# Hybrid attention block with a 32-expert top-four mixture of experts

A Trainium2 kernel in Tile, and a series of changes to it. Each change is traced through the code, then its result is given.

The kernel computes layer norm, two attention branches and a gated merge, then routes each of 512 tokens to four of 32 experts. A Stream object loads weight chunks into a small set of raw slots in list order, and the functions hung on the steps of products and products64 put routing, gathers and transposes between the expert matmuls. Experts are worked through in turns with a capacity of 64 or 128 rows; most of them scatter weighted rows to the DRAM buffer Y, and the last two are added straight into PSUM tiles seeded from acc. Pools hand bytes and banks from one tile to the next by tag, mostly with one slot per tag, and the framework derives all waits from the accesses to each tile. Tokens beyond an expert's capacity are handled in a loop that runs only when n_over is above zero.

## The inputs

The reference program's inputs, by name, type and shape:

~~~text
x: float32 [1, 512, 1024]
ln0_g: float32 [1024]
ln0_b: float32 [1024]
w_in: float32 [1, 1024, 3584]
a_sink: float32 [1, 8]
b_q_norm: float32 [1, 64]
b_k_norm: float32 [1, 64]
w_branch_a: float32 [1, 512, 1024]
w_branch_b: float32 [1, 512, 1024]
w_out: float32 [1, 1024, 1024]
ln1_g: float32 [1, 1024]
ln1_b: float32 [1, 1024]
w_router: float32 [1, 1024, 32]
b_router: float32 [1, 32]
w_gate: float32 [1, 32, 1024, 1024]
b_gate: float32 [1, 32, 1024]
w_up: float32 [1, 32, 1024, 1024]
b_up: float32 [1, 32, 1024]
w_down: float32 [1, 32, 1024, 1024]
b_down: float32 [1, 32, 1024]
ln2_g: float32 [1, 1024]
ln2_b: float32 [1, 1024]
~~~

## The kernel

This version passes the check below. Parts that the changes do not touch are left out, as marked.

~~~python
import math
from contextlib import ExitStack
from itertools import chain
import concourse.bass as bass
import concourse.tile as tile
from concourse import mybir
from concourse._compat import with_exitstack
from concourse.bass import ds
F32 = mybir.dt.float32
F32R = mybir.dt.float32r
BF16 = mybir.dt.bfloat16
I32 = mybir.dt.int32
U32 = mybir.dt.uint32
AF = mybir.ActivationFunctionType
OP = mybir.AluOpType
AX = mybir.AxisListType
PSUM = bass.MemoryType.PSUM
DRAM = bass.MemoryType.DRAM
DM = 1024
T = 512
NT = T // 128
KT = DM // 128
HD = 64
NH = 8
NE = 32
ALPHA = 2.0 ** 0.25
SCALE = HD ** -0.5
SLOPES = [2.0 ** -(h + 1) for h in range(NH)]
LN_EPS = 1e-5
RMS_EPS = 1e-6
GLU_A = 1.702
GLU_MAX = GLU_A * 7.0 / (1.0 + math.exp(-GLU_A * 7.0))
BIG = 4096.0
NB = 24
C_ID, C_IE, C_KB, C_RK, C_CAP, C_P, C_PM, C_IH, C_PH, C_KC, C_END = 0, 128, 160, 192, 224, 256, 257, 259, 260, 261, 262
SMALL = {e: e in (1, 27, 30, 31) or 2 <= e <= 24 and e % 2 == 0 for e in range(NE)} | {"o": False}
CAP = [64 if SMALL[e] else 128 for e in range(NE)]
class Stream:
# ... lines 39 to 44 left out
    def slots(self, pool, n):
        self.free += [(pool, f"raw{len(self.free)}_{i}") for i in range(n)]
    def add(self, shape, load, halves):
        self.chunks.append([shape, load, None, None])
        return self.use(len(self.chunks) - 1, halves)
    def use(self, chunk, halves):
        first = len(self.halves)
        for n, (view, make) in enumerate(halves):
            self.halves.append((chunk, view, make, n == len(halves) - 1))
        return range(first, len(self.halves))
    def load(self):
        while self.loaded < min(len(self.chunks), self.known) and self.free:
            c = self.chunks[self.loaded]
            pool, tag = c[3] = self.free.pop(0)
            raw = pool.tile([128, 2048], F32, name=tag, bufs=1)
            c[2] = raw.rearrange("p (a b) -> p a b", b=c[0][1])
            c[1](c[2])
            self.loaded += 1
    def pump(self, at):
        self.load()
        while self.split < len(self.halves) and self.split <= min(at + self.look, self.limit):
# ... lines 66 to 82 left out
    def done(self, i):
        c, _, make, last = self.halves[i]
        if make is None and last:
            self.free.append(self.chunks[c][3])
            self.load()
    def get(self, i):
        self.pump(i)
        return self.live.pop(i)
def steps(g, n):
    for _ in range(n):
        next(g, None)
@with_exitstack
def hybrid_attention_moe(ctx: ExitStack, tc: tile.TileContext, x, ln0_g, ln0_b, w_in, a_sink, b_q_norm, b_k_norm,
# ... lines 96 to 102 left out
    def pool(name, **kw):
        p = tc.alloc_tile_pool(name=name, bufs=1, reuse_waits="tile", **kw)
        opened.append(p)
        return p
    def close(*pools):
        for p in pools:
            opened.remove(p)
            p.release()
    ctx.callback(lambda: close(*opened[::-1]))
    dram = ctx.enter_context(tc.tile_pool(name="dram", bufs=1, space=DRAM))
# ... lines 113 to 119 left out
    def hl(shape):
        def make():
            return tuple(wp.tile([128, 1024], F32R, name=n, bufs=4).rearrange("p (a b) -> p a b", b=shape[1])
                         for n in ("wh", "wl"))
        return make
    def split_to(h, l, src):
        nc.scalar.activation(h, src, AF.Copy)
        nc.vector.tensor_tensor(l, src, h.bitcast(F32), op=OP.subtract)
    def mm3(o, ah, al, bh, bl, start, stop, **kw):
        for i, (a, b) in enumerate(((ah, bh), (ah, bl), (al, bh))):
            nc.tensor.matmul(o, a, b, start=start and i == 0, stop=stop and i == 2, **kw)
    def run(g):
        for _ in g:
            pass
    con = keep.tile([128, C_END], F32, name="con")
    ident = con[:, C_ID:C_ID + 128]
    acc = keep.tile([128, NT, DM], F32, name="acc")
# ... lines 137 to 139 left out
    rows = hd.tile([128, T], F32, name="kp", bufs=2)[:32, :128]
    for i, v in enumerate((ln0_g, ln0_b, ln1_g[0], ln1_b[0])):
        nc.sync.dma_start(rows[8 * i:8 * i + 8], v.rearrange("(k p) -> k p", p=128))
    sink = hd.tile([128, 2, NH], F32, name="sink")
# ... lines 144 to 146 left out
        def load(raw):
            nc.sync.dma_start(raw, wi[:, :, c0:c0 + 256])
# ... lines 149 to 161 left out
        def load(raw, c=c):
            for i, w in enumerate((w_branch_a, w_branch_b)):
                nc.sync.dma_start(raw[:, 4 * i:4 * i + 4],
                                  w.rearrange("(k p) c -> p k c", p=128)[:, :, c * 256:c * 256 + 256])
# ... lines 166 to 172 left out
    def expert_at(e):
# ... lines 174 to 178 left out
        return turn_regs[e]
    def expert_chunks(w, e, ahead=False, behind=None):
        r = []
        for c in range(4):
            def load(raw, c=c):
                v = w[0, ds(expert_at(e), 1)]
                if SMALL[e]:
                    v = v[:, c // 2 * 512:c // 2 * 512 + 512].rearrange("a (p b) f -> (a p) b f", b=4)
                    v = v[:, c % 2 * 2:c % 2 * 2 + 2]
                elif e == 0 and w is not w_down:
                    v = v.rearrange("a (j p) f -> p (a j) f", p=128)[:, 2 * c:2 * c + 2]
                else:
                    v = v.rearrange("a (p j) f -> (a p) j f", j=8)[:, 2 * c:2 * c + 2]
                st.queue.dma_start(raw, v)
            halves = [(lambda q, i=i: q[:, i:i + 1], None if SMALL[e] else hl((1, DM))) for i in range(2)]
            if behind is not None:
                r += st.use(behind + c, halves)
            else:
                r += st.add((2, DM), load, [] if ahead else halves)
        return r
    def load_gb(raw):
        for i, v in enumerate((ln2_g, ln2_b)):
            nc.sync.dma_start(raw[:, i], v.to_broadcast([128, DM]))
    def load_rank(r, q):
        src = Y[r * T + q * 256:r * T + q * 256 + 256].rearrange("(a p) d -> p a d", p=128)
        return lambda raw: nc.sync.dma_start(raw, src)
    Y = dram.tile([4 * T, DM], F32, name="Y")
    HG, HU, HD_, h_rank = {}, {}, {}, {}
    for e in range(NE + 1):
        if e < NE:
            if e == 1:
                down0 = len(st.chunks)
                expert_chunks(w_down, 0, ahead=True)
                st.known = len(st.chunks)
            HG[e] = expert_chunks(w_gate, e)
            HU[e] = expert_chunks(w_up, e)
        if e > 0:
            HD_[e - 1] = expert_chunks(w_down, e - 1, behind=down0 if e == 1 else None)
        if e == NE - 1:
            before_y = len(st.chunks)
            h_g2 = st.add((2, DM), load_gb, [(lambda q: q, None)])[0]
            h_rank = {(r, q): st.add((2, DM), load_rank(r, q), [(lambda v: v, None)])[0]
                      for q in range(2) for r in range(4)}
    st.load()
    def rstd_of(r, var, s, eps):
        n = list(r.shape)
        v, q = (keep.tile([128, 32], F32, name=f"nt{i}", bufs=2)[:, :math.prod(n[1:])] for i in range(2))
        if len(n) == 3:
            v, q = (u.rearrange("p (a b) -> p a b", b=n[2]) for u in (v, q))
        nc.vector.tensor_scalar(v, var, s, eps, op0=OP.mult, op1=OP.add)
        nc.vector.reciprocal(r, v)
        nc.scalar.activation(r, r, AF.Sqrt)
        nc.vector.tensor_tensor(q, r, r, op=OP.mult)
        nc.vector.scalar_tensor_tensor(q, q, -0.5, v, op0=OP.mult, op1=OP.mult)
        nc.vector.scalar_tensor_tensor(r, q, 1.5, r, op0=OP.add, op1=OP.mult)
    def ln_stats(rows_, eps=LN_EPS, pool=keep):
        return ln_scale(row_stats(rows_, pool), eps, pool)
    def row_stats(rows_, pool=keep):
        n = len(rows_)
        bs = pool.tile([128, n, 2, 6], F32, name="bst", bufs=2 if pool is keep else 1)
        mv = pool.tile([128, n, 2], F32, name="mv", bufs=2 if pool is keep else 1)
# ... lines 240 to 244 left out
    def ln_scale(mv, eps=LN_EPS, pool=keep):
        n = mv.shape[1]
        r = pool.tile([128, 2, n], F32, name="rstd", bufs=2 if pool is keep else 1)
# ... lines 248 to 250 left out
    def table(f):
        r = keep.tile([128, 1], F32, name="table", bufs=2)
        nc.scalar.activation(r, con[:, :1], f)
    def two(a):
        return [a[:, :512], a[:, 512:]]
    hTH = h1.tile([128, KT, T], F32R, name="hTH")
    hTL = h1.tile([128, KT, T], F32R, name="hTL")
    identr = h1.tile([128, 128], F32R, name="identr")
    cols = hd.tile([128, 4, 8], F32, name="cols")
    cols1 = keep.tile([128, 2, 8], F32, name="cols1")
# ... lines 261 to 268 left out
    p = ps.tile([128, 32], F32, name="pp", bufs=2)
# ... lines 270 to 272 left out
    def h_turn(k):
        p = ps.tile([128, T], F32, name="s", bufs=3)
        for t in range(NT):
            nc.tensor.transpose(p[:, t * 128:(t + 1) * 128], acc[:, t, k * 128:(k + 1) * 128], ident)
        f = hd.tile([128, T], F32, name="P", bufs=4)
# ... lines 278 to 284 left out
    def proj_t(half, done):
        wh, wl = st.get(half)
        p = ps.tile([128, T], F32, name="pp", bufs=2)
# ... lines 288 to 293 left out
    def proj_k(halves, done, tag, bufs):
        p = [ps.tile([128, 2, 256], F32, name=tag, bufs=bufs) for _ in range(2)]
# ... lines 296 to 308 left out
    def halves64(g):
        return slice(64 * g, 64 * g + 64), slice(64 - 64 * g, 128 - 64 * g)
# ... lines 311 to 326 left out
    def att_scores(q, kk, pair, qb, banded, scale=None):
# ... lines 328 to 330 left out
        P, S, mx = [], [], hd.tile([128, 2], F32, name="mx", bufs=3)
        for i in range(2):
            h = 2 * pair + i
            s = ps.tile([128, T], F32, name="s", bufs=3)[:, :w]
# ... lines 335 to 337 left out
            e = hd.tile([128, T], F32, name="P", bufs=4)[:, :w]
# ... lines 339 to 346 left out
        nm = hd.tile([128, 2], F32, name="nm", bufs=3)
# ... lines 348 to 352 left out
        if banded:
            es = hd.tile([128, 2], F32, name="es", bufs=3)
            nc.vector.tensor_tensor(es, sink[:, 0, 2 * pair:2 * pair + 2], nm, op=OP.add)
        sm = hd.tile([128, 2], F32, name="sm", bufs=3)
# ... lines 357 to 369 left out
    def att_turn(banded, P, k0, k1, g):
        PT = []
        for i, e in enumerate(P):
            p = ps.tile([128, NT, 128], F32, name="pt", bufs=2)
            for b in range(k1 - k0):
                nc.tensor.transpose(p[:, b], e[:, b * 128:b * 128 + 128], ident)
            t = hd.tile([128, NT, 128], F32, name="PT", bufs=2)
# ... lines 377 to 382 left out
    def att_values(o, v, pair, PT, k0, k1, g):
        for b in range(k1 - k0):
            for i in range(2):
                nc.tensor.matmul(o[64 * i:64 * i + 64, pair], v[:, k0 + b, g * 64:g * 64 + 64], PT[i][:, b],
                                 start=b == 0, stop=b == k1 - k0 - 1)
    def attention(q, kk, v, oT, banded, prep=None, scale=None):
        units = [(qb, pair) for qb in range(NT) for pair in range(4)]
        S, U, po = {}, {}, None
        for n in range(len(units) + 2):
# ... lines 392 to 399 left out
            if n >= 2:
                ob, pair = units[n - 2]
                if pair == 0:
                    po = ps.tile([128, 4, 128], F32, name="o")
# ... lines 404 to 408 left out
    def gates(halves, name, g):
        for c, half in enumerate(halves):
            def done(p):
                t = hd.tile([128, T], F32, name=f"{name}{c}")
                nc.scalar.activation(t, p, AF.Copy)
                g.append(t)
            yield from proj_t(half, done)
    kvA = h1.tile([128, 4, DM], F32R, name="kk").rearrange("p a (b c) -> p (a b) c", c=T)[:, :4]
    vA = hd.tile([128, NT, 128], F32, name="v")
    qA = h1.tile([128, NH, T], F32R, name="qs")
    oAB = [acc[:, 2 * i:2 * i + 2].rearrange("p a (b c) -> p (a b) c", c=T) for i in range(2)]
    def v_turn(vt):
        p2 = ps.tile([128, NT, 128], F32, name="s", bufs=3)
        for t in range(NT):
            nc.tensor.transpose(p2[:, t], vt[:, t * 128:(t + 1) * 128], ident)
        nc.vector.tensor_copy(vA, p2)
    pv = [ps.tile([128, T], F32, name="pt", bufs=2) for _ in range(2)]
# ... lines 426 to 443 left out
    vt = hd.tile([128, T], F32, name="f", bufs=2)
# ... lines 445 to 452 left out
    dst = hd.tile([128, T], F32, name="tab")[:, :384]
    nc.gpsimd.dma_start(dst, dist)
    bias = [hd.tile([128, T], F32, name=f"gb{h}") for h in range(NH)]
    for h in range(NH):
        nc.vector.tensor_scalar(bias[h][:, :384], dst, -SLOPES[h] / SCALE, None, op0=OP.mult)
    zero = hd.tile([128, T], F32, name="u", bufs=1)
# ... lines 459 to 469 left out
    kvB = h1.tile([128, 4, DM], F32R, name="kk").rearrange("p a (b c) -> p (a b) c", c=T)[:, :4]
    vB = hd.tile([128, NT, 128], F32, name="v")
    qB = h1.tile([128, NH, T], F32R, name="qs")
    rk = hd.tile([128, NT, 2, HD], F32, name="gb3")
    rq = [hd.tile([128, NH, HD], F32, name=f"gb{4 + t}") for t in range(NT)]
    rs = hd.tile([128, NT, 10], F32, name="rs")
    qkn = hd.tile([128, T], F32, name="P", bufs=4)[:, :128].rearrange("p (a d) -> p a d", a=2)
    nc.gpsimd.dma_start(qkn[:, 0], b_q_norm.to_broadcast([128, HD]))
    nc.gpsimd.dma_start(qkn[:, 1], b_k_norm.to_broadcast([128, HD]))
    ropes = hd.tile([128, NT, 2, HD], F32, name="f", bufs=2)
    nc.gpsimd.dma_start(ropes, rope.rearrange("(t p) a d -> p t a d", p=128))
    tab = [hd.tile([128, NT, 2, HD], F32, name="tab"), hd.tile([128, NT, 2, HD], F32, name="f", bufs=2)]
# ... lines 482 to 489 left out
    def kv_done(t, p):
        nc.scalar.activation(rk[:, t].rearrange("p g d -> p (g d)"), p[:, :128], AF.Copy)
        nc.scalar.activation(vB[:, t], p[:, 128:], AF.Copy)
    def mean_square(dst, src):
        n, d = src.shape[1], hd.tile([128, T], F32, name="P", bufs=4)
        d = d[:, :n * HD].rearrange("p (n d) -> p n d", d=HD)
        nc.vector.tensor_tensor(d, src, src, op=OP.mult)
        nc.vector.reduce_sum(dst, d, AX.X)
    def rotate(eng, src, scale, i, t):
        n = src.shape[1]
        u = hd.tile([128, T], F32, name="u", bufs=1)[:, :n * HD].rearrange("p (n d) -> p n d", d=HD)
# ... lines 501 to 510 left out
    def q_done(c):
        def done(t, p):
            s = slice(c * 256, c * 256 + 256)
            nc.scalar.activation(rq[t].rearrange("p n d -> p (n d)")[:, s], p, AF.Copy)
            if c == 0:
                sq[t] = hd.tile([128, T], F32, name="P", bufs=4)
# ... lines 517 to 521 left out
    def k_parts(t):
        d = parts["k", t] = hd.tile([128, 2, 2, 2, HD], F32R, name="kp", bufs=2)
        src = rk[:, t][:, :, None].to_broadcast([128, 2, 2, HD])
        nc.scalar.activation(d[:, :, 0], src, AF.Copy)
        nc.vector.tensor_tensor(d[:, :, 1], src, d[:, :, 0].bitcast(F32), op=OP.subtract)
    def k_turn(t):
        d = parts.pop(("k", t))
        p = ps.tile([128, 4, 128], F32R, name="pt", bufs=2)
# ... lines 530 to 533 left out
    def q_parts(t):
        parts[t] = []
        for i in range(2):
            d = hd.tile([128, 4, 2, HD], F32R, name="kp", bufs=2)
# ... lines 538 to 541 left out
    def q_turn(t):
        for i, d in enumerate(parts.pop(t)):
            p = ps.tile([128, 4, 128], F32R, name="pt", bufs=2)
# ... lines 545 to 597 left out
    for i, n in enumerate(("qs", "kk")):
        d = h1.tile([128, 4, DM], F32R, name=n).rearrange("p a (b c) -> p (a b) c", c=T)
# ... lines 600 to 605 left out
    M = []
    for cc in range(4):
        for i, g in enumerate((gA, gB)):
            wh, wl = st.get(h_br[2 * cc + i])
            for c in (2 * cc, 2 * cc + 1):
                nc.scalar.activation(g[c], g[c], AF.Sigmoid)
                p = ps.tile([128, T], F32, name="s", bufs=3)
# ... lines 613 to 616 left out
        for c in (2 * cc, 2 * cc + 1):
            m = hd.tile([128, T], F32, name="f", bufs=2)
            nc.vector.tensor_tensor(m, gA[c], gB[c], op=OP.add)
            h, l = hd.tile([128, T], F32R, name=f"ga{c}"), hd.tile([128, T], F32R, name=f"gb{c}")
# ... lines 621 to 623 left out
    for n, v in (("g1", ln1_g), ("b1", ln1_b)):
        for i in range(2):
            gv[n, i] = hd.tile([128, T], F32, name="P", bufs=4)
            nc.gpsimd.dma_start(gv[n, i], v[:, i * 512:i * 512 + 512].to_broadcast([128, 512]))
    wr = hd.tile([128, 2, KT, NE], F32, name="tab")
    nc.gpsimd.dma_start(wr[:, 0], w_router[0].rearrange("(k p) e -> p k e", p=128))
    nc.vector.tensor_tensor(wr[:, 1], wr[:, 0], cols[:, 2][:, :, None].to_broadcast([128, KT, NE]), op=OP.mult)
    cb = hd.tile([128, NE], F32, name="cb")
    nc.gpsimd.dma_start(cb, b_router.to_broadcast([128, NE]))
    p = ps.tile([128, NE], F32, name="o")
# ... lines 634 to 637 left out
    h1d = dram.tile([T, DM], F32, name="h1d")
# ... lines 639 to 644 left out
    def mix(t, o, k, w, last):
        for i in range(2):
            s = slice(i * 512, i * 512 + 512)
            mm3(o[i], *(m[:, t * 128:t * 128 + 128] for m in M[k]), w[0][:, 0, s], w[1][:, 0, s], False, last,
                skip_group_check=True)
    z = {}
    def norm(t, o):
        (r, nmr), = ln_stats([o], LN_EPS / ALPHA ** 2)
        z[t] = [hd.tile([128, T], F32, name=("ga", "gb")[i] + str(t)) for i in range(2)]
        for i in range(2):
            nc.scalar.activation(z[t][i], o[i], AF.Identity, bias=nmr, scale=r)
    zt = {}
    def z_turn(t):
        zt[t] = []
        for i in range(2):
            p = ps.tile([128, 4, 128], F32, name="pp", bufs=2)
            for j in range(4):
                nc.tensor.transpose(p[:, j], z[t][i][:, j * 128:j * 128 + 128], ident)
            zt[t].append(hd.tile([128, 4, 128], F32, name="kp", bufs=2))
            nc.scalar.activation(zt[t][i], p, AF.Copy)
    def route(t):
        p = ps.tile([128, NE], F32, name="pp", bufs=2)
        for k in range(KT):
            nc.tensor.matmul(p, zt[t][k // 4][:, k % 4], wr[:, 1, k], start=k == 0, stop=k == KT - 1)
        nc.vector.tensor_tensor(lg[:, t], p, cb, op=OP.add)
        nc.vector.max(m8[:, t], lg[:, t])
        nc.vector.memset(m8[:, t, 4:], 3e38)
        nc.vector.match_replace(hot[:, t], m8[:, t], lg[:, t], -3e38)
        nc.vector.tensor_tensor(hotb[:, t], lg[:, t], hot[:, t], op=OP.not_equal)
    def affine(t):
        for i in range(2):
            a, eng = acc[:, t, i * 512:i * 512 + 512], nc.gpsimd
            eng.tensor_tensor(a, z[t][i], gv["g1", i], op=OP.mult)
            eng.tensor_tensor(a, a, gv["b1", i], op=OP.add)
        nc.gpsimd.dma_start(h1d[t * 128:t * 128 + 128], acc[:, t])
    def find(d, places, ts, eng, small=False):
        for t in ts:
            eng.tensor_scalar(d[:, t], cnt64 if small else cnt1, places[:, t:t + 1], None, op0=OP.is_equal)
    def places(t):
        p = ps.tile([128, NE], F32, name="pt", bufs=2)
        for u in range(t + 1):
            nc.tensor.matmul(p, tri if u == t else ones, hotb[:, u], start=u == 0, stop=u == t)
        nc.vector.scalar_tensor_tensor(posp[:, t], p, 1.0, hotb[:, t], op0=OP.add, op1=OP.mult)
        nc.vector.tensor_scalar(hot0[:, t], cnt1, posp[:, t, 0:1], None, op0=OP.is_equal)
    def pick(t, first, last):
        for k in range(KT):
            nc.tensor.matmul(zp[k // 4][:, k % 4], z[t][k // 4][:, k % 4 * 128:k % 4 * 128 + 128], hot0[:, t],
                             start=first and k % 4 == 0, stop=last, skip_group_check=True)
    oo = [[ps.tile([128, T], F32, name=n, bufs=b) for _ in range(2)] for n, b in (("pp", 2), ("pt", 2), ("s", 3))]
    oo.append([ps.tile([128, T], F32, name=n, bufs=b) for n, b in (("s", 3), ("o", 1))])
# ... lines 695 to 699 left out
    lh = rp.tile([128, 2, NT, NE], F32, name="lh")
    lg, hot = lh[:, 0], lh[:, 1]
    m8 = rp.tile([128, NT, 8], F32, name="m8")
    hotb = rp.tile([128, NT, NE], BF16, name="hotb")
    od = hd.tile([128, 2, 128], F32, name="PT", bufs=2)
    nc.gpsimd.dma_start(od, order)
    to = rp.tile([128, 2, 128], BF16, name="to")
    tri, ones = to[:, 0], to[:, 1]
    cnt64 = tri
    cnt1 = rp.tile([128, 128], BF16, name="cnt1")
# ... lines 710 to 712 left out
    posp = rp.tile([128, NT, NE], F32, name="posp")
    def hots_of(places, eng=nc.vector, n=0, pool=rp, small=False):
        d = pool.tile([128, NT, 128], BF16, name=f"hots{n % 2}")
        if places is not None:
            find(d, places, range(NT), eng, small)
        return d
    hots = {}
    hot0 = hd.tile([128, NT, 128], F32, name="PT", bufs=2)
    bgu = rp.tile([128, 2, T], F32R, name="bgu")
    es = rp.tile([128, 2, NE], F32R, name="es")
    def selectors(turns, e0, e1):
        for h in range(2):
            nc.vector.tensor_scalar(es[:, h, e0:e1], turns[:, e0:e1], con[:, C_PM + h:C_PM + h + 1], None,
                                    op0=OP.is_equal)
    selectors(iota_e, 0, 1)
    raws = []
    for i in range(4):
        raws.append(hd.tile([128, T], F32, name=("u", "v", "f", "f")[i], bufs=(1, 1, 2, 2)[i])[:32])
        nc.gpsimd.dma_start(raws[i], (b_gate, b_up)[i // 2][0][:, i % 2 * T:i % 2 * T + T])
    def biases(i):
        if i > 1:
            nc.vector.tensor_scalar(raws[i], raws[i], 1.0, None, op0=OP.add)
        q = i % 2 * 64
        split_to(bgu[q:q + 32, i // 2], bgu[q + 32:q + 64, i // 2], raws[i])
# ... lines 737 to 743 left out
    aux = rp.tile([128, NT, NE, 6], BF16, name="aux")
# ... lines 745 to 747 left out
    for t in range(NT):
# ... lines 749 to 763 left out
        if t < 3:
            affine(t)
    route(2)
    zp = [ps.tile([128, 4, 128], F32, name="s", bufs=3) for _ in range(2)]
    pick(0, True, False)
    pick(1, False, False)
    affine(3)
    z_turn(3)
# ... lines 772 to 774 left out
    route(3)
    pick(2, False, False)
    places(3)
    cnt = keep.tile([128, NE], F32, name="cnt")
    small = hd.tile([128, T], F32, name="u", bufs=1)
    key, kcol, cmp_, rk1 = small[:32, 0:32], small[:32, 32:33], small[:32, 64:96], small[:32, 96:97]
    atT = rp.tile([32, NE], F32, name="atT")
    def count(p):
        for t in range(NT):
            nc.tensor.matmul(p, ones, hotb[:, t], start=t == 0, stop=t == NT - 1)
        nc.vector.tensor_copy(cnt, p)
    p = ps.tile([128, NE + 1], F32, name="pt", bufs=2)
# ... lines 787 to 794 left out
    nc.vector.reduce_sum(rk1, cmp_, AX.X)
    nc.vector.tensor_scalar(atT, con[:32, C_RK:C_RK + NE], rk1, None, op0=OP.is_equal)
    nc.vector.tensor_copy(cnt, p[:, :NE])
    pn = ps.tile([128, NE], F32, name="pp", bufs=2)
    nc.tensor.matmul(pn, con[:32, C_P:C_P + 1].to_broadcast([32, 128]), atT, start=True, stop=True)
    st.limit = 1 << 30
    close(hd)
    ax = pool("ax")
    mp = pool("mp")
    def turned(*names):
        return [mp.tile([128, 8, 128], F32R, name=n) for n in names]
    tokI = ax.tile([128, NE], I32, name="tokI")
    dstI = ax.tile([128, NE], I32, name="dstI")
    wgt = ax.tile([128, NE], F32, name="wgt")
    turnI = ax.tile([1, NE], I32, name="turnI")
    turns = ax.tile([128, NE], F32, name="turns")
# ... lines 811 to 814 left out
    XT = {0: turned("xth", "xtl")}
    for k in range(KT):
        f = mp.tile([128, T], F32, name="rT")[:, k % 4 * 128:k % 4 * 128 + 128]
# ... lines 818 to 823 left out
    ps = pool("pm", space=PSUM)
    def select(dst, n, hots, a, c0, c1):
        for t in range(NT):
            nc.tensor.matmul(dst, hots[:, t], a[:, t, c0:c1], start=t == 0, stop=t == NT - 1)
    def tokens_of(tok, p):
        nc.vector.scalar_tensor_tensor(tok, p[:, :, 0], BIG, p[:, :, 1], op0=OP.add, op1=OP.add)
    def weights_of(wgt, dest, p, tok, turns=("o",)):
        for i, e in enumerate(turns):
            nc.vector.scalar_tensor_tensor(dest[:, i:i + 1], p[:, i:i + 1, 5], float(2 * T if SMALL[e] else T),
                                           tok[:, i:i + 1], op0=OP.mult, op1=OP.add)
        nc.vector.tensor_scalar(wgt, p[:, :, 2], 1.0 / GLU_A, None, op0=OP.mult)
        for j in (3, 4):
            nc.vector.scalar_tensor_tensor(wgt, p[:, :, j], 1.0 / GLU_A, wgt, op0=OP.mult, op1=OP.add)
    def start(e0, n):
        for e in range(e0, e0 + n):
            hots[e] = hots_of(posp[:, :, e], nc.gpsimd, e, small=SMALL[e])
    def choose(e0, n):
        c = 6
        p = ps.tile([128, 2, 8], F32, name="t", bufs=2)
        for i in range(n):
            select(p[:, i, :c], 1, hots[e0 + i], aux[:, :, e0 + i], 0, c)
        q = mp.tile([128, 2, 8], F32, name="picked", bufs=2)[:, :n, :c]
        nc.vector.tensor_copy(q, p[:, :n, :c])
        tokens_of(tokI[:, e0:e0 + n], q)
        for e in range(e0, e0 + n):
            if SMALL[e]:
                nc.vector.tensor_scalar(tokI[:, e:e + 1], tokI[:, e:e + 1], 2.0, con[:, C_IH:C_IH + 1], op0=OP.mult,
                                        op1=OP.add)
        weights_of(wgt[:, e0:e0 + n], dstI[:, e0:e0 + n], q, tokI[:, e0:e0 + n], range(e0, e0 + n))
    xg = mp.tile([128, DM], F32, name="xg0")
    nc.gpsimd.memset(xg, 0.0)
    def gather(x_, tok, small=False):
        src, n = (h1d[:].rearrange("r (h d) -> (r h) d", h=2), 2 * T) if small else (h1d[:], T)
        nc.gpsimd.indirect_dma_start(out=x_[:, :T] if small else x_, out_offset=None, in_=src,
                                     in_offset=bass.IndirectOffsetOnAxis(ap=tok, axis=0), bounds_check=n - 1,
                                     oob_is_err=False)
    def turn(h, l, src, i):
        p = ps.tile([128, 4, 128], F32, name="t", bufs=2)
        for j in range(4):
            nc.tensor.transpose(p[:, j], src[:, 4 * i + j::8], ident)
        split_to(h[:, 4 * i:4 * i + 4], l[:, 4 * i:4 * i + 4], p)
    st.slots(mp, 3)
    st.load()
    ew = keep.tile([128, NT, 2], F32, name="ew")
    R, RP = lh[:, 1], lh[:, 0]
    def by_expert(src, name):
        d = mp.tile([32, T], F32, name=name).rearrange("p (t c) -> p t c", t=NT)
        p = ps.tile([32, NT, 128], F32, name="t", bufs=2)
        for t in range(NT):
            nc.tensor.transpose(p[:, t], src[:, t], ident)
        nc.scalar.activation(d, p, AF.Copy)
        return d
    def by_turn(dst, src):
        p = ps.tile([128, NT, NE], F32, name="t", bufs=2)
        for t in range(NT):
            nc.tensor.matmul(p[:, t], src[:, t], atT, start=True, stop=True)
        nc.vector.tensor_copy(dst, p)
    nc.vector.tensor_tensor(R, lg, m8[:, :, 0:1].to_broadcast([128, NT, NE]), op=OP.subtract)
    nc.scalar.activation(R, R, AF.Exp)
    nc.vector.tensor_tensor(R, R, hotb, op=OP.mult)
    nc.vector.reduce_sum(ew[:, :, 0:1], R, AX.X)
    nc.vector.reciprocal(ew[:, :, 1:2], ew[:, :, 0:1])
    nc.vector.tensor_tensor(R, R, ew[:, :, 1:2].to_broadcast([128, NT, NE]), op=OP.mult)
    rb = {}
    def places_of_experts():
        rb["p"] = by_expert(posp, "rT")
    def places_by_turn():
        by_turn(posp, rb.pop("p"))
        nc.vector.tensor_scalar(hotb, posp, 0.0, None, op0=OP.is_gt)
        nc.vector.tensor_copy(cnt64.rearrange("p (a b) -> p a b", a=2),
                              cnt1[:, None, :64].to_broadcast([128, 2, 64]))
    def weights_of_experts():
        rb["r"] = by_expert(R, "rT")
    def weights_by_turn():
        by_turn(RP, rb["r"])
    def parts_by_turn():
        tmp = mp.tile([128, 3, NT, NE], F32, name="y")
        tmp, a, b = tmp[:, 0], tmp[:, 1], tmp[:, 2]
        nc.vector.tensor_copy(a, hotb)
        for d in (1, 2, 4, 8, 16):
            nc.vector.tensor_copy(b[:, :, :d], a[:, :, :d])
            nc.vector.tensor_tensor(b[:, :, d:], a[:, :, d:], a[:, :, :NE - d], op=OP.add)
            a, b = b, a
        nc.vector.tensor_tensor(aux[:, :, :, 5], a, hotb, op=OP.subtract)
        nc.vector.tensor_copy(aux[:, :, :, 2], RP)
        nc.vector.tensor_tensor(tmp, RP, aux[:, :, :, 2], op=OP.subtract)
        nc.vector.tensor_copy(aux[:, :, :, 3], tmp)
        nc.vector.tensor_tensor(aux[:, :, :, 4], tmp, aux[:, :, :, 3], op=OP.subtract)
        count(ps.tile([128, NE], F32, name="t", bufs=2))
    AT, G, U = {}, {}, {}
    def products64(halves, xt, sel, q, name, at):
        o = ps.tile([128, T], F32, name=f"{name}0")
        for j, half in enumerate(halves):
            for f in at.get(j, ()):
                f()
            w = st.get(half)
            if j == 0 and sel is not None:
                nc.tensor.matmul(o, sel, bgu[:, q], start=True, stop=False, skip_group_check=True)
            for i in range(2):
                nc.tensor.matmul(o[64 * i:64 * i + 64], xt(j), w[:, 0, i * 512:i * 512 + 512],
                                 start=j == 0 and sel is None, stop=j == 7, skip_group_check=True)
            st.done(half)
        return o
    def products(halves, xt, sel, q, name, at, get=None):
        o = [ps.tile([128, T], F32, name=f"{name}{i}") for i in range(2)]
# ... lines 929 to 938 left out
    def silu(e):
        if SMALL[e]:
            G[e] = mp.tile([128, T], F32, name="sg")
            nc.scalar.activation(G[e], PG[e], AF.Silu, scale=GLU_A)
            return
        G[e] = mp.tile([128, DM], F32, name="sg")
        for i in range(2):
            nc.scalar.activation(G[e][:, i * 512:i * 512 + 512], PG[e][i], AF.Silu, scale=GLU_A)
    def act(e, i):
        s = slice(i * 512, i * 512 + 512)
        u = PU[e] if SMALL[e] else PU[e][i]
        nc.vector.tensor_scalar(u, u, -6.0, 8.0, op0=OP.max, op1=OP.min)
        nc.vector.scalar_tensor_tensor(G[e][:, s], G[e][:, s], GLU_MAX, u, op0=OP.min, op1=OP.mult)
    def result(o, w, to, dest):
        y = mp.tile([128, DM], F32, name="y")
# ... lines 954 to 957 left out
    def result64(o, w, dest):
        y = mp.tile([128, T], F32, name="y")
# ... lines 960 to 963 left out
    PG, PU, PD = {}, {}, {}
    def sel_of(e):
        if SMALL[e]:
            return sel64[e]
        return [es[:, q, e:e + 1].to_broadcast([128, 128]) for q in range(2)]
    sel64 = {}
    def turned64(d, src):
        p = ps.tile([128, 4, 128], F32, name="t", bufs=2)
# ... lines 972 to 975 left out
    def x_turn(e, i):
        if e < NE:
            if SMALL[e]:
                if i:
                    return
                sel64[e] = mp.tile([128, 128], F32R, name="bd" if e == 1 else "xtl")
                nc.scalar.activation(sel64[e].rearrange("p (a b) -> p a b", a=2),
                                     es[:, :, e:e + 1].to_broadcast([128, 2, 64]), AF.Copy)
                XT[e] = turned64(mp.tile([128, 4, 128], F32, name="y" if e == 1 else "xth"), xg)
                i = 1
            else:
                if i == 0:
                    XT[e] = turned("xth", "xtl")
                turn(*XT[e], xg, i)
            if i == 1 and e + 1 < NE:
                gather(xg, tokI[:, e + 1:e + 2], SMALL[e + 1])
    def a_turn(e, i):
        if SMALL[e]:
            if i == 0:
                AT[e] = turned64(mp.tile([128, 4, 128], F32, name="xth" if e == NE - 1 else "ath"), G[e])
            return
        if i == 0:
            AT[e] = turned("ath", "atl")
        turn(*AT[e], G[e], i)
    def r_turn():
        rb["b"] = mp.tile([32, DM], F32, name="bd")
        nc.gpsimd.dma_start(rb["b"], b_down[0])
    def base(t, i):
        p = ps.tile([128, T], F32, name="t", bufs=2)
        s = slice(i * 512, i * 512 + 512)
        nc.tensor.matmul(p, rb["r"][:, t], rb["b"][:, s], start=True, stop=True)
        nc.vector.scalar_tensor_tensor(acc[:, t, s], acc[:, t, s], ALPHA, p, op0=OP.mult, op1=OP.add)
    def add_rank(r, t, src):
        nc.gpsimd.dma_start(acc[:, t], src[r * T + t * 128:r * T + t * 128 + 128], accum_op=OP.add)
    def add_chunk(r, q):
        v = st.get(h_rank[r, q])
        for t in (2 * q, 2 * q + 1):
            nc.vector.tensor_tensor(acc[:, t], acc[:, t], v[:, t % 2], op=OP.add)
        st.done(h_rank[r, q])
    lastT, lastY, lastP = {}, {}, {}
    def last_turn(e):
        if not lastT:
            d = mp.tile([128, 2, NT, 128], F32, name="bd")
            lastT.update({i: d[:, i] for i in range(2)})
        p = ps.tile([128, NT, 128], F32, name="t", bufs=2)
        for t in range(NT):
            nc.tensor.transpose(p[:, t], posp[:, t, e:e + 1].to_broadcast([128, 128]), ident)
        nc.vector.tensor_scalar(lastT[e % 2], p, con[:, C_PH:C_PH + 1], None, op0=OP.is_equal)
    def last_result(e):
        lastY[e] = mp.tile([128, T], F32, name="y" if e % 2 else "sg")
        nc.scalar.activation(lastY[e], PD[e], AF.Copy, scale=wgt[:, e:e + 1])
    def last_acc(t, part=range(2)):
        for i in part:
            n, b = ((("u0", 1), ("u1", 1)), (("d1", 1), ("g1", 1)), (("t", 2), ("t", 2)), (("g0", 1), ("d0", 1)))[t][i]
            lastP[t, i] = ps.tile([128, T], F32, name=n, bufs=b)
            nc.tensor.matmul(lastP[t, i], ident, two(acc[:, t])[i], start=True, stop=False, skip_group_check=True)
    def last_add(e, t, part=range(2)):
        for i in part:
            s = slice(64 * i, 64 * i + 64)
            nc.tensor.matmul(lastP[t, i], lastT[e % 2][s, t], lastY[e][s], start=False, stop=e == NE - 1,
                             skip_group_check=True)
    eb = ax.tile([128, 3, NB + 1], F32, name="eb")
    ct = ax.tile([1, 1 + NB], I32, name="ct")
    def blocks():
        nov = mp.tile([128, T], F32, name="rT")[:, :4 * NE].rearrange("p (a b) -> p a b", a=4)
        x = nov[:, 3]
        nc.vector.tensor_tensor(x, cnt, con[:, C_CAP:C_CAP + NE], op=OP.subtract)
        nc.vector.tensor_scalar(nov[:, 0], x, 0.0, None, op0=OP.is_gt)
        for c in (128.0, 256.0, 384.0):
            nc.vector.scalar_tensor_tensor(nov[:, 0], x, c, nov[:, 0], op0=OP.is_gt, op1=OP.add)
        a, b = nov[:, 1], nov[:, 2]
        nc.vector.tensor_copy(a, nov[:, 0])
        for d in (1, 2, 4, 8, 16):
            nc.vector.tensor_copy(b[:, :d], a[:, :d])
            nc.vector.tensor_tensor(b[:, d:], a[:, d:], a[:, :NE - d], op=OP.add)
            a, b = b, a
        nc.vector.tensor_tensor(b, a, nov[:, 0], op=OP.subtract)
        nc.vector.scalar_tensor_tensor(b, b, 128.0, con[:, C_CAP:C_CAP + NE], op0=OP.mult, op1=OP.subtract)
        blk = mp.tile([128, DM], F32, name="bd")[:, :NB * NE].rearrange("p (a b) -> p a b", b=NE)
        of = mp.tile([128, DM], F32, name="y")[:, :NB * NE].rearrange("p (a b) -> p a b", b=NE)
        bc = [128, NB, NE]
        num = iota_e[:, :NB, None]
        nc.vector.tensor_tensor(blk, a[:, None].to_broadcast(bc), num.to_broadcast(bc), op=OP.is_le)
        nc.vector.reduce_sum(eb[:, 0, :NB, None], blk, AX.X)
        nc.vector.tensor_tensor(blk, eb[:, 0, :NB, None].to_broadcast(bc), iota_e[:, None].to_broadcast(bc),
                                op=OP.is_equal)
        nc.vector.tensor_tensor(of, blk, b[:, None].to_broadcast(bc), op=OP.mult)
        nc.vector.reduce_sum(eb[:, 1, :NB, None], of, AX.X)
        nc.vector.scalar_tensor_tensor(eb[:, 1, :NB], iota_e[:, :NB], 128.0, eb[:, 1, :NB], op0=OP.mult,
                                       op1=OP.subtract)
        nc.vector.tensor_tensor(of, blk, turns[:, None].to_broadcast(bc), op=OP.mult)
        nc.vector.reduce_sum(eb[:, 2, :NB, None], of, AX.X)
        nc.vector.tensor_copy(ct[:, 0:1], a[:1, NE - 1:NE])
        nc.vector.tensor_copy(ct[:, 1:], eb[:1, 2, :NB])
    def kind(e):
        return products64 if SMALL[e] else products
    def gates_of(e, at):
        PG[e] = kind(e)(HG[e], XT[e], sel_of(e), 0, "g", at)
    def ups_of(e, at):
        at[0] = [lambda: silu(e)]
        PU[e] = kind(e)(HU[e], XT[e], sel_of(e), 1, "u", at)
        act(e, 0)
        if not SMALL[e]:
            act(e, 1)
    def first_rows():
        choose(0, 2)
        gather(xg, tokI[:, 1:2], SMALL[1])
        start(2, 1)
    gates_of(0, {1: [places_of_experts], 2: [places_by_turn, weights_of_experts, lambda: start(0, 2)],
                 3: [weights_by_turn], 4: [parts_by_turn], 6: [first_rows]})
    ups_of(0, {1: [lambda: choose(2, 1)], 2: [lambda: start(3, 2)], 4: [lambda: choose(3, 2)], 6: [lambda: x_turn(1, 0)]})
    for e in range(NE):
        f = e + 1
        if f < NE:
            gates_of(f, {5: [lambda: a_turn(e, 0)], 6: [lambda: a_turn(e, 1)]})
            at = {}
            n = min(2, NE - 3 - f)
            if f % 2 == 0 and n > 0:
                at[2] = [lambda: start(f + 3, n)]
                at[4] = [lambda: choose(f + 3, n)]
            if f == 3:
                at[1] = [r_turn]
            if 4 <= f < 8:
                at[3] = [lambda: base(f - 4, 0)]
                at[5] = [lambda: base(f - 4, 1)]
            if f == 10:
                at[6] = [blocks]
            ups_of(f, at)
            at = {5: [lambda: x_turn(e + 2, 0)], 6: [lambda: x_turn(e + 2, 1)]}
            if e == NE - 3:
                at[2] = [lambda: last_turn(f)]
            if e == NE - 2:
                at = {2: [lambda: a_turn(f, 0)], 4: [lambda: last_turn(f)]}
        else:
            at = {6: [lambda: table(AF.Sqrt)]}
        PD[e] = kind(e)(HD_[e], AT[e], None, None, "d", at)
        if e >= NE - 2:
            last_result(e)
        elif SMALL[e]:
            result64(PD[e], wgt[:, e:e + 1], dstI[:, e:e + 1])
        else:
# ... lines 1117 to 1120 left out
        if e == NE - 2:
            gb = st.get(h_g2)
            for q in range(2):
                for r in range(4):
                    add_chunk(r, q)
                for t in (2 * q, 2 * q + 1):
                    part = range(2 if t < 3 else 1)
                    last_acc(t, part)
                    last_add(e, t, part)
    def slot(dtype):
        p, tag = st.free.pop(0)
        return p.tile([128, 2, DM], dtype, name=tag, bufs=1)
    st.free = [f for f in st.free if f[0] is not mp]
    res = [f[:, i] for f in (slot(F32), slot(F32)) for i in range(2)]
    def ln2_norm(ts, of):
        for t, (r, nmr) in zip(ts, ln_scale(row_stats([of(t) for t in ts]))):
            for a, z in zip(of(t), two(res[t])):
                nc.scalar.activation(z, a, AF.Identity, bias=nmr, scale=r)
    def ln2_affine(t):
        for i in range(2):
            nc.vector.tensor_tensor(two(res[t])[i], two(res[t])[i], two(gb[:, 0])[i], op=OP.mult)
            eng = nc.vector if 2 * t + i > 4 else nc.gpsimd
            eng.tensor_tensor(two(res[t])[i], two(res[t])[i], two(gb[:, 1])[i], op=OP.add)
        nc.sync.dma_start(out[t * 128:t * 128 + 128], res[t])
    for t in range(NT):
        if t == 3:
            last_acc(t, [1])
            last_add(NE - 2, t, [1])
        last_add(NE - 1, t)
    for t in (0, 2):
        ln2_norm((t, t + 1), lambda t: [lastP[t, i] for i in range(2)])
    for t in range(NT):
        ln2_affine(t)
    n_over = nc.values_load(ct[:1, 0:1], min_val=0, max_val=NB)
    with tc.If(n_over > 0):
        for t in range(NT):
            for i in range(2):
                nc.vector.tensor_copy(two(acc[:, t])[i], lastP[t, i])
    close(ps, mp)
    with tc.If(n_over > 0):
        mp, ps = pool("lp"), pool("lps", space=PSUM)
        Y2 = dram.tile([4 * T, DM], F32, name="Y2")
        zero = mp.tile([128, DM], F32, name="y")
        nc.vector.memset(zero, 0.0)
        for i in range(16):
            nc.gpsimd.dma_start(Y2[i * 128:i * 128 + 128], zero)
        xg = mp.tile([128, DM], F32, name="xg0")
        nc.gpsimd.memset(xg, 0.0)
        with tc.For_i(0, n_over, 1) as i:
            eng = [mybir.EngineType.SP]
            e = nc.values_load(ct[:1, ds(i + 1, 1)], engines=eng, min_val=0, max_val=NE - 1)
            col = mp.tile([128, 3], F32, name="col")
            for j in range(3):
                nc.vector.tensor_copy(col[:, j:j + 1], eb[:, j, ds(i, 1)])
            oh = mp.tile([128, NE], F32, name="oh")
            nc.vector.tensor_scalar(oh, iota_e, col[:, 0:1], None, op0=OP.is_equal)
            pe = mp.tile([128, NT, NE], F32, name="pe")
            nc.vector.tensor_tensor(pe, posp, oh[:, None].to_broadcast([128, NT, NE]), op=OP.mult)
            pl = mp.tile([128, NT], F32, name="pl")
            nc.vector.reduce_sum(pl[:, :, None], pe, AX.X)
            nc.vector.tensor_scalar(pl, pl, col[:, 1:2], None, op0=OP.subtract)
            ae = mp.tile([128, NT, 6, NE], F32, name="ae")
            nc.vector.tensor_tensor(ae, aux.rearrange("p t e c -> p t c e"),
                                    oh[:, None, None].to_broadcast([128, NT, 6, NE]), op=OP.mult)
            a8 = mp.tile([128, NT, 6], F32, name="a8")
            nc.vector.reduce_sum(a8[:, :, :, None], ae, AX.X)
            ab = mp.tile([128, NT, 6], BF16, name="ab")
            nc.vector.tensor_copy(ab, a8)
            p = ps.tile([128, 1, 6], F32, name="t", bufs=2)
            select(p[:, 0], 1, hots_of(pl, pool=mp), ab, 0, 6)
            q = mp.tile([128, 1, 6], F32, name="picked")
            nc.vector.tensor_copy(q, p)
            ti, di = (mp.tile([128, 1], I32, name=f"i{j}") for j in range(2))
            w1 = mp.tile([128, 1], F32, name="w1")
# ... lines 1195 to 1197 left out
            sel = mp.tile([128, 2], F32R, name="sel")
            nc.vector.tensor_tensor(sel, con[:, C_PM:C_PM + 2], col[:, 2:3].to_broadcast([128, 2]), op=OP.is_equal)
            def fetch(w):
                def get(j):
                    raw = mp.tile([128, DM], F32, name="raw", bufs=3)
                    nc.sync.dma_start(raw, w[0, ds(e, 1)].rearrange("a (p j) f -> (a p) j f", j=8)[:, j])
                    h, l = hl((1, DM))()
                    split_to(h[:, 0], l[:, 0], raw)
                    return h, l
# ... lines 1207 to 1227 left out
_INS = ["x", "ln0_g", "ln0_b", "w_in", "a_sink", "b_q_norm", "b_k_norm", "w_branch_a", "w_branch_b", "w_out", "ln1_g",
# ... lines 1229 to 1257 left out
def kernel(**inputs):
# ... lines 1259 to 1263 left out
    for name, a in [*((n, inputs[n]) for n in _INS), *_tables().items()]:
        a = np.ascontiguousarray(a)
        arrays[f"in_{name}_dram"] = a
        args.append(nc.dram_tensor(f"in_{name}_dram", a.shape, mybir.dt.from_np(a.dtype), kind="ExternalInput").ap())
    args.append(nc.dram_tensor("out_0_dram", (1, T, DM), F32, kind="ExternalOutput").ap())
# ... lines 1269 to 1272 left out
~~~

## The check

Each version is built for the chip and then run in the instruction-level simulator with its race detector on. The run must end, and the outputs must be finite and agree with the reference within bounds. A version can fail by a data race (a PSUM bank conflict among them), a semaphore race, a deadlock, NaN or inf, wrong values, a read of memory that it has not written, or a refusal by the build. The simulator fills memory that was never written with NaN and refuses most reads of bytes that still belong to an earlier tile. Tile gives a tile its slot at its first write; tiles of one tag take their slots in the order in which the code first writes them, while other ready work may be reordered; a deadlock over slots is found when the kernel is built.

## Change 1, to the kernel above

~~~diff
--- before.py
+++ after.py
@@ -212,13 +212,13 @@
                 st.known = len(st.chunks)
             HG[e] = expert_chunks(w_gate, e)
             HU[e] = expert_chunks(w_up, e)
-        if e > 0:
-            HD_[e - 1] = expert_chunks(w_down, e - 1, behind=down0 if e == 1 else None)
         if e == NE - 1:
             before_y = len(st.chunks)
             h_g2 = st.add((2, DM), load_gb, [(lambda q: q, None)])[0]
             h_rank = {(r, q): st.add((2, DM), load_rank(r, q), [(lambda v: v, None)])[0]
                       for q in range(2) for r in range(4)}
+        if e > 0:
+            HD_[e - 1] = expert_chunks(w_down, e - 1, behind=down0 if e == 1 else None)
     st.load()
     def rstd_of(r, var, s, eps):
         n = list(r.shape)
@@ -1024,16 +1024,20 @@
     def last_result(e):
         lastY[e] = mp.tile([128, T], F32, name="y" if e % 2 else "sg")
         nc.scalar.activation(lastY[e], PD[e], AF.Copy, scale=wgt[:, e:e + 1])
-    def last_acc(t, part=range(2)):
-        for i in part:
+    def last_acc(t):
+        for i in range(2):
             n, b = ((("u0", 1), ("u1", 1)), (("d1", 1), ("g1", 1)), (("t", 2), ("t", 2)), (("g0", 1), ("d0", 1)))[t][i]
-            lastP[t, i] = ps.tile([128, T], F32, name=n, bufs=b)
-            nc.tensor.matmul(lastP[t, i], ident, two(acc[:, t])[i], start=True, stop=False, skip_group_check=True)
-    def last_add(e, t, part=range(2)):
-        for i in part:
-            s = slice(64 * i, 64 * i + 64)
-            nc.tensor.matmul(lastP[t, i], lastT[e % 2][s, t], lastY[e][s], start=False, stop=e == NE - 1,
-                             skip_group_check=True)
+            if (t, i) == (3, 1) and len(lastY) < 2:
+                return
+            if (t, i) not in lastP:
+                lastP[t, i] = ps.tile([128, T], F32, name=n, bufs=b)
+                nc.tensor.matmul(lastP[t, i], ident, two(acc[:, t])[i], start=True, stop=False, skip_group_check=True)
+    def last_add(e, t, stop=False):
+        for i in range(2):
+            if (t, i) in lastP:
+                s = slice(64 * i, 64 * i + 64)
+                nc.tensor.matmul(lastP[t, i], lastT[e % 2][s, t], lastY[e][s], start=False, stop=stop,
+                                 skip_group_check=True)
     eb = ax.tile([128, 3, NB + 1], F32, name="eb")
     ct = ax.tile([1, 1 + NB], I32, name="ct")
     def blocks():
@@ -1087,7 +1091,7 @@
     for e in range(NE):
         f = e + 1
         if f < NE:
-            gates_of(f, {5: [lambda: a_turn(e, 0)], 6: [lambda: a_turn(e, 1)]})
+            gates_of(f, {1: [blocks] if f == 10 else [], 5: [lambda: a_turn(e, 0)], 6: [lambda: a_turn(e, 1)]})
             at = {}
             n = min(2, NE - 3 - f)
             if f % 2 == 0 and n > 0:
@@ -1105,9 +1109,18 @@
             if e == NE - 3:
                 at[2] = [lambda: last_turn(f)]
             if e == NE - 2:
-                at = {2: [lambda: a_turn(f, 0)], 4: [lambda: last_turn(f)]}
+                gb = st.get(h_g2)
+                a_turn(f, 0)
+                last_turn(f)
+                for r in range(4):
+                    add_chunk(r, 0)
+                for r in range(4):
+                    add_chunk(r, 1)
+                at = {1: [lambda: last_acc(0)], 3: [lambda: last_acc(1)], 6: [lambda: last_acc(2)]}
         else:
-            at = {6: [lambda: table(AF.Sqrt)]}
+            at = {2 * j + 1: [lambda t=j: last_add(e - 1, t)] for j in range(3)}
+            at[0] = [lambda: last_acc(3)]
+            at[6] = [lambda: table(AF.Sqrt)]
         PD[e] = kind(e)(HD_[e], AT[e], None, None, "d", at)
         if e >= NE - 2:
             last_result(e)
@@ -1118,15 +1131,6 @@
         if e == NE - 3:
             st.known = 1 << 30
             st.load()
-        if e == NE - 2:
-            gb = st.get(h_g2)
-            for q in range(2):
-                for r in range(4):
-                    add_chunk(r, q)
-                for t in (2 * q, 2 * q + 1):
-                    part = range(2 if t < 3 else 1)
-                    last_acc(t, part)
-                    last_add(e, t, part)
     def slot(dtype):
         p, tag = st.free.pop(0)
         return p.tile([128, 2, DM], dtype, name=tag, bufs=1)
@@ -1144,9 +1148,9 @@
         nc.sync.dma_start(out[t * 128:t * 128 + 128], res[t])
     for t in range(NT):
         if t == 3:
-            last_acc(t, [1])
-            last_add(NE - 2, t, [1])
-        last_add(NE - 1, t)
+            last_acc(t)
+            last_add(NE - 2, t)
+        last_add(NE - 1, t, True)
     for t in (0, 2):
         ln2_norm((t, t + 1), lambda t: [lastP[t, i] for i in range(2)])
     for t in range(NT):
~~~

The change puts the h_g2 and h_rank chunks ahead of expert NE - 2's down chunks, moves the final Y additions and lastP seeding earlier, and adds a blocks call in gates_of(10). Two things are to be checked: whether the h_rank loads still read Y only after every result is written, and whether each lastP tile takes its bank after its last reader and receives both last_add products once.

Chunks are loaded in list order while `self.loaded` is below `self.known`. `before_y` now stands behind HU[31] and still in front of h_g2 and the eight h_rank chunks; HD_[30] and HD_[31] follow. The lift `st.known = 1 << 30` comes under `if e == NE - 3`, behind the result branch, and experts 30 and 31 go to last_result, which writes no row of Y. The loads therefore follow the last write of Y. The gets run h_g2, q = 0, q = 1, HD_[30], which is stream order.

last_acc(0) takes u0 and u1 after act(31, 0); last_acc(1) takes d1 and g1, last used by expert 29; last_acc(2) takes both "t" slots after a_turn(31, 0) and last_turn(31). Tile (3, 0) takes g0 after silu(31), and `len(lastY) < 2` holds (3, 1) back until last_result(31) has read d0.

All eight add_chunk calls precede the seeds. Expert 30 is added at steps 1, 3 and 5 for t = 0 to 2 and in the final loop for t = 3; expert 31 once per t with stop. Both blocks calls write equal eb and ct.

Verdict: it passes the check.

Result: the version passed the check.

## Change 2, to the kernel above

~~~diff
--- before.py
+++ after.py
@@ -805,6 +805,7 @@
         return [mp.tile([128, 8, 128], F32R, name=n) for n in names]
     tokI = ax.tile([128, NE], I32, name="tokI")
     dstI = ax.tile([128, NE], I32, name="dstI")
+    tok1 = ax.tile([128, 1], I32, name="tok1")
     wgt = ax.tile([128, NE], F32, name="wgt")
     turnI = ax.tile([1, NE], I32, name="turnI")
     turns = ax.tile([128, NE], F32, name="turns")
@@ -834,9 +835,17 @@
         nc.vector.tensor_scalar(wgt, p[:, :, 2], 1.0 / GLU_A, None, op0=OP.mult)
         for j in (3, 4):
             nc.vector.scalar_tensor_tensor(wgt, p[:, :, j], 1.0 / GLU_A, wgt, op0=OP.mult, op1=OP.add)
-    def start(e0, n):
+    def start(e0, n, eng=None):
         for e in range(e0, e0 + n):
-            hots[e] = hots_of(posp[:, :, e], nc.gpsimd, e, small=SMALL[e])
+            hots[e] = hots_of(posp[:, :, e], eng or nc.gpsimd, e, small=SMALL[e])
+    def first_tokens():
+        p = ps.tile([128, 1, 2], F32, name="t", bufs=2)
+        select(p[:, 0], 1, hots[1], aux[:, :, 1], 0, 2)
+        q = mp.tile([128, 2, 8], F32, name="picked", bufs=2)[:, :1, :2]
+        nc.vector.tensor_copy(q, p)
+        tokens_of(tok1, q)
+        nc.vector.tensor_scalar(tok1, tok1, 2.0, con[:, C_IH:C_IH + 1], op0=OP.mult, op1=OP.add)
+        gather(xg, tok1, True)
     def choose(e0, n):
         c = 6
         p = ps.tile([128, 2, 8], F32, name="t", bufs=2)
@@ -878,15 +887,16 @@
         for t in range(NT):
             nc.tensor.matmul(p[:, t], src[:, t], atT, start=True, stop=True)
         nc.vector.tensor_copy(dst, p)
-    nc.vector.tensor_tensor(R, lg, m8[:, :, 0:1].to_broadcast([128, NT, NE]), op=OP.subtract)
-    nc.scalar.activation(R, R, AF.Exp)
-    nc.vector.tensor_tensor(R, R, hotb, op=OP.mult)
-    nc.vector.reduce_sum(ew[:, :, 0:1], R, AX.X)
-    nc.vector.reciprocal(ew[:, :, 1:2], ew[:, :, 0:1])
-    nc.vector.tensor_tensor(R, R, ew[:, :, 1:2].to_broadcast([128, NT, NE]), op=OP.mult)
     rb = {}
     def places_of_experts():
         rb["p"] = by_expert(posp, "rT")
+    def weights():
+        nc.vector.tensor_tensor(R, lg, m8[:, :, 0:1].to_broadcast([128, NT, NE]), op=OP.subtract)
+        nc.scalar.activation(R, R, AF.Exp)
+        nc.vector.tensor_tensor(R, R, hotb, op=OP.mult)
+        nc.vector.reduce_sum(ew[:, :, 0:1], R, AX.X)
+        nc.vector.reciprocal(ew[:, :, 1:2], ew[:, :, 0:1])
+        nc.vector.tensor_tensor(R, R, ew[:, :, 1:2].to_broadcast([128, NT, NE]), op=OP.mult)
     def places_by_turn():
         by_turn(posp, rb.pop("p"))
         nc.vector.tensor_scalar(hotb, posp, 0.0, None, op0=OP.is_gt)
@@ -909,6 +919,7 @@
         nc.vector.tensor_tensor(tmp, RP, aux[:, :, :, 2], op=OP.subtract)
         nc.vector.tensor_copy(aux[:, :, :, 3], tmp)
         nc.vector.tensor_tensor(aux[:, :, :, 4], tmp, aux[:, :, :, 3], op=OP.subtract)
+    def turns_counted():
         count(ps.tile([128, NE], F32, name="t", bufs=2))
     AT, G, U = {}, {}, {}
     def products64(halves, xt, sel, q, name, at):
@@ -1077,17 +1088,15 @@
         act(e, 0)
         if not SMALL[e]:
             act(e, 1)
-    def first_rows():
-        choose(0, 2)
-        gather(xg, tokI[:, 1:2], SMALL[1])
-        start(2, 1)
-    gates_of(0, {1: [places_of_experts], 2: [places_by_turn, weights_of_experts, lambda: start(0, 2)],
-                 3: [weights_by_turn], 4: [parts_by_turn], 6: [first_rows]})
-    ups_of(0, {1: [lambda: choose(2, 1)], 2: [lambda: start(3, 2)], 4: [lambda: choose(3, 2)], 6: [lambda: x_turn(1, 0)]})
+    gates_of(0, {1: [places_of_experts, weights],
+                 4: [places_by_turn, lambda: start(1, 1, nc.vector), lambda: start(0, 1), weights_of_experts],
+                 5: [first_tokens], 6: [weights_by_turn], 7: [parts_by_turn]})
+    ups_of(0, {2: [turns_counted, lambda: choose(0, 2), lambda: start(2, 2)], 5: [lambda: choose(2, 1), lambda: start(4, 1)],
+               6: [lambda: x_turn(1, 0)]})
     for e in range(NE):
         f = e + 1
         if f < NE:
-            gates_of(f, {5: [lambda: a_turn(e, 0)], 6: [lambda: a_turn(e, 1)]})
+            gates_of(f, {1: [blocks] if f == 10 else [], 3: [lambda: choose(3, 2)] if f == 1 else [], 5: [lambda: a_turn(e, 0)], 6: [lambda: a_turn(e, 1)]})
             at = {}
             n = min(2, NE - 3 - f)
             if f % 2 == 0 and n > 0:
@@ -1098,8 +1107,6 @@
             if 4 <= f < 8:
                 at[3] = [lambda: base(f - 4, 0)]
                 at[5] = [lambda: base(f - 4, 1)]
-            if f == 10:
-                at[6] = [blocks]
             ups_of(f, at)
             at = {5: [lambda: x_turn(e + 2, 0)], 6: [lambda: x_turn(e + 2, 1)]}
             if e == NE - 3:
~~~

The change defers the routing-weight computation into weights, fetches expert 1's rows through first_tokens and tok1, and reschedules the start, choose, count and blocks calls. Two things are to be checked: whether weights reads lg and hotb before weights_by_turn and places_by_turn overwrite them, and whether every choose reads its hots tiles after their start and before the next start reuses their slots.

lg and RP are both `lh[:, 0]`, R is `lh[:, 1]`. weights stands at step 1 of gates_of(0) and reads lg, m8 and hotb. places_by_turn rewrites hotb at step 4, and weights_by_turn writes RP at step 6, after weights_of_experts has turned R into "rT". The "rT" slot itself passes from rb["p"], read by places_by_turn, to rb["r"] within step 4. So weights has its inputs whole.

start(1, 1) and start(0, 1) fill "hots1" and "hots0" after places_by_turn has made cnt64. first_tokens needs only aux columns 0 and 1; choose(0, 2) comes at step 2 of ups_of(0), after parts_by_turn wrote columns 2 to 5. start(2, 2) follows it, choose(2, 1) reads hots[2], and start(4, 1) takes "hots0" only then. choose(3, 2) at gates_of(1) reads hots[3] and hots[4]; start(5, 2) waits for ups_of(2).

Column 3 of tokI is first gathered by x_turn(2, 0) in PD[0], after gates_of(1). blocks runs once, at f = 10, past base's last read at f = 7.

Verdict: it passes the check.

Result: the version passed the check.

## Change 3, to the kernel above

~~~diff
--- before.py
+++ after.py
@@ -1087,7 +1087,7 @@
     for e in range(NE):
         f = e + 1
         if f < NE:
-            gates_of(f, {5: [lambda: a_turn(e, 0)], 6: [lambda: a_turn(e, 1)]})
+            gates_of(f, {1: [blocks] if f == 10 else [], 5: [lambda: a_turn(e, 0)], 6: [lambda: a_turn(e, 1)]})
             at = {}
             n = min(2, NE - 3 - f)
             if f % 2 == 0 and n > 0:
@@ -1098,8 +1098,8 @@
             if 4 <= f < 8:
                 at[3] = [lambda: base(f - 4, 0)]
                 at[5] = [lambda: base(f - 4, 1)]
-            if f == 10:
-                at[6] = [blocks]
+            if f == 2:
+                at[1] = [blocks]
             ups_of(f, at)
             at = {5: [lambda: x_turn(e + 2, 0)], 6: [lambda: x_turn(e + 2, 1)]}
             if e == NE - 3:
~~~

The change calls blocks at step 1 of gates_of(10) and at step 1 of ups_of(2), in place of step 6 of ups_of(10). Two things are to be checked: whether blocks at f == 2 can take the "rT" and "bd" slots in an order consistent with base's later reads of rb["r"] and rb["b"], and whether its second run leaves the same eb and ct.

`by_expert(R, "rT")` puts rb["r"] into the only slot of "rT" in mp. base reads it at f = 4 to 7, two halves each, so the slot is free after eight matmuls. blocks at f == 2 asks for the same tag: its first instruction, `nc.vector.tensor_tensor(x, cnt, ...)`, writes nov and must wait for that slot.

The eight matmuls also read rb["b"], the "bd" tile that r_turn makes at f == 3. "bd" has one slot as well, and its tiles are first written in code order: sel64[1], then blk of blocks, then rb["b"]. blk is computed from a, which lives in nov. The circle is closed: nov waits for base to free "rT"; base waits for rb["b"]; rb["b"] waits for its turn behind blk; blk waits for nov. With one slot per tag nothing on it can move, and the build meets this before anything is simulated.

The second place does no harm by itself: both calls read cnt, con, turns and iota_e and rewrite every column they fill, so eb and ct would agree.

Verdict: it deadlocks.

Result: the version deadlocked.

~~~text
DeadlockException: Deadlock detected!
Tile rT_4504 (needed by I-4505, InstTensorTensor from kernel.py::1042) is waiting for a slot of tag 'rT' (without tag= or offset=, a tile's tag is its name) of pool 'mp' (bufs=1); all of that tag's slots are held by rT_3989.
Tile t_4629 (needed by I-4630, InstMatmult from kernel.py::863) is waiting for a slot of tag 't' (without tag= or offset=, a tile's tag is its name) of pool 'pm' (bufs=2); all of that tag's slots are held by t_4555, t_4604.
Tile raw0_1_4643 (needed by I-4644, InstDMACopy from kernel.py::192) is waiting for a slot of tag 'raw0_1' (without tag= or offset=, a tile's tag is its name) of pool 'wp' (bufs=1); all of that tag's slots are held by raw0_1_4389.
If the tiles on a line above must be live at the same time, raise bufs= for their tag or give some of them another tag.
[cut]
~~~

## Change 4, on top of change 2

~~~diff
--- before.py
+++ after.py
@@ -1096,7 +1096,7 @@
     for e in range(NE):
         f = e + 1
         if f < NE:
-            gates_of(f, {1: [blocks] if f == 10 else [], 3: [lambda: choose(3, 2)] if f == 1 else [], 5: [lambda: a_turn(e, 0)], 6: [lambda: a_turn(e, 1)]})
+            gates_of(f, {1: [blocks] if f == 10 else [], 5: [lambda: a_turn(e, 0)], 6: [lambda: a_turn(e, 1)]})
             at = {}
             n = min(2, NE - 3 - f)
             if f % 2 == 0 and n > 0:
~~~

The change removes the choose(3, 2) call from step 3 of gates_of(1). Two things are to be checked: whether columns 3 and 4 of tokI, dstI and wgt are still written before gather and the result functions read them, and whether the slots of hots[3] and hots[4] pass properly to the tiles that start(5, 2) makes.

tokI, dstI and wgt get their columns from choose. choose(0, 2) fills columns 0 and 1, and choose(2, 1) fills column 2. In the loop `choose(f + 3, n)` starts at f = 2 with columns 5 and 6 and goes up to 31. With the call in gates_of(1) gone, columns 3 and 4 have no writer.

The first reader comes in PD[0]. Step 5 calls x_turn(2, 0); expert 2 is small, so i becomes 1 and the function ends in `gather(xg, tokI[:, e + 1:e + 2], SMALL[e + 1])`, which is column 3. tokI lies in ax, opened right behind `close(hd)`, on bytes that hd gave back. The gather thus takes its 128 row indices from bytes that still belong to an earlier tile, and the simulator refuses the read. A chip would use stale bits as indices, and the rows for expert 3 would be wrong.

The slots are in order: hots[3] in "hots1" and hots[4] in "hots0" have no reader, and start(5, 2) simply takes both after their writes. The missing dstI and wgt columns are needed only later, at expert 3's result.

Verdict: it reads memory that it has not written, or goes out of bounds.

Result: the version read memory that it had not written, or went out of bounds.

~~~text
RuntimeError: Attempt to read data for sbuf tensor tokI_3878 (id: 561) accessed memory that's potentially conflicting with
  - kp_3798 (line 663, id: 553)
~~~

## Change 5, on top of change 2

~~~diff
--- before.py
+++ after.py
@@ -887,6 +887,12 @@
         for t in range(NT):
             nc.tensor.matmul(p[:, t], src[:, t], atT, start=True, stop=True)
         nc.vector.tensor_copy(dst, p)
+    nc.vector.tensor_tensor(R, lg, m8[:, :, 0:1].to_broadcast([128, NT, NE]), op=OP.subtract)
+    nc.scalar.activation(R, R, AF.Exp)
+    nc.vector.tensor_tensor(R, R, hotb, op=OP.mult)
+    nc.vector.reduce_sum(ew[:, :, 0:1], R, AX.X)
+    nc.vector.reciprocal(ew[:, :, 1:2], ew[:, :, 0:1])
+    nc.vector.tensor_tensor(R, R, ew[:, :, 1:2].to_broadcast([128, NT, NE]), op=OP.mult)
     rb = {}
     def places_of_experts():
         rb["p"] = by_expert(posp, "rT")
@@ -919,7 +925,6 @@
         nc.vector.tensor_tensor(tmp, RP, aux[:, :, :, 2], op=OP.subtract)
         nc.vector.tensor_copy(aux[:, :, :, 3], tmp)
         nc.vector.tensor_tensor(aux[:, :, :, 4], tmp, aux[:, :, :, 3], op=OP.subtract)
-    def turns_counted():
         count(ps.tile([128, NE], F32, name="t", bufs=2))
     AT, G, U = {}, {}, {}
     def products64(halves, xt, sel, q, name, at):
@@ -1088,11 +1093,13 @@
         act(e, 0)
         if not SMALL[e]:
             act(e, 1)
-    gates_of(0, {1: [places_of_experts, weights],
-                 4: [places_by_turn, lambda: start(1, 1, nc.vector), lambda: start(0, 1), weights_of_experts],
-                 5: [first_tokens], 6: [weights_by_turn], 7: [parts_by_turn]})
-    ups_of(0, {2: [turns_counted, lambda: choose(0, 2), lambda: start(2, 2)], 5: [lambda: choose(2, 1), lambda: start(4, 1)],
-               6: [lambda: x_turn(1, 0)]})
+    def first_rows():
+        choose(0, 2)
+        gather(xg, tokI[:, 1:2], SMALL[1])
+        start(2, 1)
+    gates_of(0, {1: [places_of_experts], 2: [places_by_turn, weights_of_experts, lambda: start(0, 2)],
+                 3: [weights_by_turn], 4: [parts_by_turn], 6: [first_rows]})
+    ups_of(0, {1: [lambda: choose(2, 1)], 2: [lambda: start(3, 2)], 4: [lambda: choose(3, 2)], 6: [lambda: x_turn(1, 0)]})
     for e in range(NE):
         f = e + 1
         if f < NE:
~~~

The change restores the inline weight computation, first_rows and the earlier schedule for expert 0, keeping the choose(3, 2) call in gates_of(1) and the blocks call in gates_of(10). Two things are to be checked: whether the repeated choose(3, 2) finds hots[3] and hots[4] intact and rewrites the same tokI, dstI and wgt, and whether R is complete before weights_by_turn overwrites lg through RP.

start(3, 2) at step 2 of ups_of(0) writes hots[3] into "hots1" and hots[4] into "hots0". The next tiles of these tags come from start(5, 2) at step 2 of ups_of(2). Both choose(3, 2) calls, at step 4 of ups_of(0) and step 3 of gates_of(1), lie between. aux is complete since parts_by_turn and has no printed writer after it. tokens_of overwrites columns 3 and 4 before the doubling for expert 4, and the first tensor_scalar on wgt overwrites too, so nothing is doubled or added twice. Column 3 is first gathered by x_turn(2, 0) in PD[0], after gates_of(1), so no gather sees a half-rewritten index.

The inline lines compute R from lg, m8 and hotb ahead of gates_of(0). places_by_turn rewrites hotb at step 2, weights_of_experts then transposes R into "rT", and weights_by_turn writes RP, which is lg, at step 3. The subtraction that reads lg is therefore ordered before that write, and R is whole when transposed.

first_rows at step 6 chooses after parts_by_turn at step 4. blocks runs at f = 10, after base's last read at f = 7.

Verdict: it passes the check.

Result: the version passed the check.
